# A change to a kernel

A Trainium2 kernel in raw Bass. Each change is traced through the code before it is run; then its result is given, and at the end why.

## The inputs

From the reference program:

~~~python
D_MODEL = 1024
BATCH = 1
SEQ = 512
DEPTH = 1
D_A = D_MODEL
K_A = 3
D_B = D_MODEL
K_B = 31
N_MEM = 256
N_HEADS = 4
HEAD_DIM = D_MODEL // N_HEADS
D_ATT = N_HEADS * HEAD_DIM
N_BRANCH = 3
D_FF = 2816
K_F = 3
EPS = 1e-6
IN_SPLITS = (3 * D_A, 3 * D_A + 2 * D_B, 3 * D_A + 2 * D_B + D_ATT)
D_IN = 3 * D_A + 2 * D_B + D_ATT + N_BRANCH * D_MODEL
N_MIXERS = 4
NEG = -1e30
BIG = 1e30
T5_BUCKETS = 32
T5_MAX_DIST = 128
ATTN_HEADS = 16
HEAD_DIM_2 = D_MODEL // ATTN_HEADS
KV_HEADS = 4
GQA = ATTN_HEADS // KV_HEADS
Q_BLOCK = 128
SWA_WINDOW = 128
RWKV_HEAD = 64
RWKV_HEADS = D_MODEL // RWKV_HEAD
RWKV_LORA_W = 64
RWKV_LORA_A = 64
RWKV_GN_EPS = 64e-5
NSA_CMP_LEN = 32
NSA_CMP_STRIDE = 16
NSA_CMP_HIDDEN = 128
NSA_SEL_LEN = 64
NSA_TOPK = 16
NSA_WINDOW = 512
NSA_SEL_QCHUNK = 64
LRU_WIDTH = 1280
LRU_BLOCKS = 16
LRU_BLOCK = LRU_WIDTH // LRU_BLOCKS
LRU_C = 8.0
CONV_WIDTH = 4
_drawn_inputs = setup_inputs
def setup_inputs(seed=0):
    out = dict(first_inputs(seed))
    for name, value in second_inputs(seed + 1).items():
        if name != "x":
            out[name + "_2"] = value
    return out
def setup_inputs(seed=0):
    import zlib
    import numpy as np
    out = dict(_drawn_inputs(seed))
    spreads = {}
    factors = {'norm_mix_g': 2.859,
     'norm_mem_g': 8.0,
     'b_gate': 8.0,
     'conv_b_bias': 4.177,
     'ln_b_g': 7.733,
     'ln_b_b': 8.0,
     'norm_ffn_g': 4.333,
     'norm_final_g': 2.913,
     'norm_g_2': 5.023,
     'a_sinks_2': 33.825}
    for name, (base, spread) in spreads.items():
        noise = np.random.default_rng([zlib.crc32(name.encode()), seed]).standard_normal(out[name].shape)
        drawn = base * np.exp(spread * noise) if base else spread * noise
        out[name] = __import__('jax').numpy.asarray(drawn.astype(out[name].dtype))
    for name, factor in factors.items():
        out[name] = (out[name] * factor).astype(out[name].dtype)
    return out
~~~

## The kernel

This version passes the check below. Parts that the changes do not touch are left out, as marked.

~~~python
from contextlib import ExitStack
import concourse.bass as bass
from concourse import mybir
F32 = mybir.dt.float32
F32R = mybir.dt.float32r
ALU = mybir.AluOpType
ACT = mybir.ActivationFunctionType
AX_X = mybir.AxisListType.X
P = 128
SEQ = 512
D = 1024
KT = D // P
MEM = 256
TAPS = 31
F_TILES = 22
HEADS_A, HEADS_B, KV_B = 4, 16, 4
# ... lines 17 to 20 left out
SLOTS = 4
R_KV = 0
R_LONG = 4
R_Q = 8
R_SHORT = 10
# ... lines 26 to 31 left out
R_QKV = 47
R_Z = 50
R_LAST = 52
ROUNDS = 54
DOWN_SKIPS = 4
# ... lines 37 to 41 left out
LN_MEAN = 4
LN_CENTRE = {5: (0, 1), 6: (2, 3), 7: (4, 5), 8: (6, 7)}
# ... lines 44 to 49 stand in the diff
                  ("gate_b", 3 * KT), ("short_w", 3 * KT), ("g_ffn", KT), ("ffn_w", 3 * 2 * F_TILES),
                  ("g_final", KT), ("g_second", KT), ("g_last", KT), ("sinks", HEADS_B)):
# ... lines 52 to 55 left out
def build(nc, weights, x, mem, params, consts, table, onehot, out):
    with ExitStack() as ctx:
        base = 16512
        top = [0]
        def sb(name, shape, dt, kb=None):
            n = 4
            for v in shape[1:]:
                n *= v
            if kb is None:
                at = TEMPS + top[0]
                top[0] += (n + 31) // 32 * 32
            else:
                at = int(kb * 1024)
            return nc.alloc_sbuf_tensor_at(name, shape, dt, offset=base + at)
        TEMPS = 185 * 1024
        def sem(name):
            return ctx.enter_context(nc.semaphore(name))
# ... lines 73 to 77 left out
        long_u = sb("long_u", [P, KT, SEQ + 1], F32, 80)
# ... lines 79 to 102 left out
        q2 = sb("q2", [P, KT, SEQ], F32, 129)
        k2 = sb("k2", [P, 2, SEQ], F32, 145)
# ... lines 105 to 113 stand in the diff
        sw_probs = [probs, sb("sw_probs1", [P, 4, 2 * P], F32, 169)]
        sw_probs_t = [probs_t, sb("sw_probs_t1", [P, 2, SEQ], F32, 173)]
        par = sb("par", [P, N_PARAMS], F32)
# ... lines 117 to 124 stand in the diff
        stat_col = sb("stat_col", [P, 8], F32)
        root_col = sb("root_col", [P, 8], F32)
        small = sb("small", [P, 6, 4], F32)
        sw_small = [small, sb("sw_small1", [P, 6, 4], F32), sb("sw_small2", [P, 6, 4], F32)]
        sw_probs.append(gate.rearrange("p a (b c) -> p (a b) c", b=2))
        gain2 = sb("gain2", [P, KT], F32)
        assert TEMPS + top[0] + base <= 229344, TEMPS + top[0] + base - 229344
        short_c = gate[:, 0, :]
        short_t = gate[:, 1, :]
# ... lines 134 to 140 stand in the diff
        neg_sb = sb("neg_sb", [HEADS_B, 3 * P], F32, 70)
        ones, ident = ones_sb[:, :], ident_sb[:, :]
        def col(name, j):
            return par[:, bass.ds(j + PARAMS[name], 1)]
        acc = ctx.enter_context(nc.psum_tensor("acc", [P, SLOTS, SEQ], F32))
        side = ctx.enter_context(nc.psum_tensor("side", [P, 4, SEQ], F32))
# ... lines 147 to 151 left out
        unit_done = sem("unit_done")
        taken = [sem(f"result_taken{s}") for s in range(SLOTS)]
# ... lines 154 to 157 left out
        pads_set = sem("pads_set")
# ... lines 159 to 168 left out
        act_low = sem("act_low")
        conv_step = sem("conv_step")
# ... lines 171 to 177 left out
        mean_done = sem("mean_done")
        mean_read = sem("mean_read")
# ... lines 180 to 207 left out
        gained_cleared = sem("gained_cleared")
# ... lines 209 to 222 left out
        sw_turned = sem("sw_turned")
        sw_turned_act = sem("sw_turned_act")
# ... lines 225 to 237 stand in the diff
        def older(step):
            return sum(1 for t in range(step) if t % 8 >= 2)
# ... lines 240 to 248 stand in the diff
            for i in range(2):
                sp.dma_start(mem_in[:, 4 * i:4 * i + 4, :], mem[:, 4 * i:4 * i + 4, :]).then_inc(mem_landed[i], 16)
# ... lines 251 to 260 left out
                sp.dma_start(out[:, j, :], result[:, j, :]).then_inc(stored, 16)
            sp.wait_ge(stored, 16 * KT)
# ... lines 263 to 269 stand in the diff
            pool.dma_start(table_sb[:, :], table).then_inc(tables_landed, 16)
            pool.dma_start(onehot_sb[:, :], onehot[0:32, :]).then_inc(tables_landed, 16)
# ... lines 272 to 282 left out
        def _(act):
            def round_high(m, s):
# ... lines 285 to 288 left out
                act.activation(w_high[:, s, :], raw[s][:, :], ACT.Copy).then_inc(weight_high, 1)
            def ahead(m, s):
                round_high(m + (s + 2) // 4, (s + 2) % 4)
# ... lines 292 to 321 left out
            for m in range(R_KV, R_LONG):
                for s in range(SLOTS):
# ... lines 324 to 330 left out
                    elif s % 2 == 1:
                        act.wait_ge(unit_done, 4 * m + s + 1)
                        at = 4 * P * (m - 2) + 2 * P * (s // 2)
                        for t in range(2):
                            act.activation(v_mem[:, t, at:at + 2 * P], acc[:, s - 1 + t, 0:2 * P], ACT.Copy)\
                               .then_inc(taken[s - 1 + t], 1)
# ... lines 337 to 345 left out
            with act.Fori(R_Q, R_SHORT) as m:
                for s in range(SLOTS):
                    ahead(m, s)
                    act.wait_ge(unit_done, 4 * m + (s + 1))
                    act.activation(q[:, 4 * m + (s - 4 * R_Q), :], acc[:, s, :], ACT.Copy,
                                   scale=1.0 / 16).then_inc(taken[s], 1)
            def attend(head, stage):
                if stage == 1:
                    act.wait_ge(scores_done, head + 1)
                    act.wait_ge(row_max, head + 1)
                    for t in range(4):
# ... lines 357 to 367 stand in the diff
                           .then_inc(o_high_done, 1)
            def short_body(i):
                for e in range(12):
                    m, s, tile, what = 3 * i + (R_SHORT + e // 4), e % 4, 4 * i + e // 3, e % 3
                    ahead(m, s)
                    attend(2 * i + e // 6, e % 6)
                    if what == 0:
                        act.wait_ge(unit_done, 4 * m + (s + 1))
                        at_least(act, short_step, 4 * tile - 3)
                        if tile == 0:
                            act.wait_ge(taken[1], R_SHORT)
                        act.activation(short_c, acc[:, s, :], ACT.Copy).then_inc(taken[s], 1)
                    if what == 2:
                        act.wait_ge(short_step, 4 * tile + 4)
                        act.activation(ya_high[:, tile, :], part[:, e // 3 % 2, :], ACT.Copy)\
# ... lines 383 to 388 stand in the diff
                    if s % 2 == 1:
                        gate_of(m, s // 2, col("gate_b", 2 * m + (s // 2 - 2 * first + KT * branch)))
                    if extra:
                        extra(m, s)
            def merge_high(m, s):
                if s % 2 == 1:
                    j = 2 * m + (s // 2 - 2 * R_MIX_B)
                    act.wait_ge(merge_done, j + (KT + 1))
                    act.activation(m_high[:, j, :], merged[:, j, :], ACT.Copy).then_inc(merged_high, 1)
            with act.Fori(R_MIX_A, R_MIX_C) as m:
                mix_round(m, R_MIX_A, 0)
            def ln_work(m, s):
# ... lines 401 to 406 left out
                for k in LN_TILES.get(i, ()):
                    act.wait_ge(ln_scaled, k + 1)
                    act.activation(part[:, k % 2, :], part[:, k % 2, :], ACT.Silu, bias=col("ln_b", k),
                                   scale=col("ln_g", k)).then_inc(ln_silu, 1)
                    act.wait_ge(ln_silu, k + 1)
                    act.activation(yb_high[:, k, :], part[:, k % 2, :], ACT.Copy).then_inc(ln_high, 1)
            for m in range(R_MIX_C, R_MIX_B):
                mix_round(m, R_MIX_C, 2, ln_work)
            with act.Fori(R_MIX_B, R_OUT) as m:
                mix_round(m, R_MIX_B, 1, merge_high)
            def residual_round(m, first, norm, src):
# ... lines 418 to 424 stand in the diff
                residual_round(m, R_OUT, N_FFN, x1)
            root(N_FFN)
            high_tiles(2 * KT, h_high, SEQ)
            def up_round(m):
                for s in range(SLOTS):
                    ahead(m, s)
# ... lines 431 to 433 left out
                    act.wait_ge(unit_done, 4 * m + (s + 1))
                    at_least(act, ffn_mul, 2 * m + (half - 2 * R_UP - 1))
                    act.activation(ffn_y[s], acc[:, s, :], ACT.Copy, scale=col("ffn_w", w)).then_inc(ffn_first, 1)
                    if s % 2 == 1:
                        act.wait_ge(taken[s - 1], m + 1)
                        act.activation(ffn_y[s - 1], ffn_y[s - 1], ACT.Silu).then_inc(ffn_silu, 1)
                        act.wait_ge(ffn_mul, j + 1)
                        act.activation(f_high[:, j, :], part[:, half, :], ACT.Copy).then_inc(ffn_high, 1)
# ... lines 442 to 444 left out
            def down_body(i):
                for e in range(12):
                    m, s, n = 3 * i + (R_DOWN + e // 4), e % 4, 4 * i + e // 3
                    ahead(m, s)
                    if e % 3 == 2:
                        act.wait_ge(taken[e // 3], i + (R_DOWN + 1))
# ... lines 451 to 458 left out
            act.activation(root_col[:, 4:8], stat_col[:, 4:8], ACT.Sqrt, scale=float(D)).then_inc(root2_done, 1)
            root(N_FINAL)
            high_tiles(3 * KT, xn_high, SEQ)
            for m in range(R_QKV, R_QKV + 2):
                for s in range(SLOTS):
                    ahead(m, s)
                    act.wait_ge(unit_done, 4 * m + s + 1)
                    act.activation(q2[:, 4 * (m - R_QKV) + s, :], acc[:, s, :], ACT.Copy, scale=1.0 / 8)\
                       .then_inc(taken[s], 1)
            m = R_QKV + 2
            for s in range(SLOTS):
# ... lines 470 to 472 left out
                act.wait_ge(unit_done, 4 * m + s + 1)
                if s < 2:
                    act.activation(k2[:, s, :], acc[:, s, :], ACT.Copy).then_inc(taken[s], 1)
                else:
                    for t in range(2):
# ... lines 478 to 488 stand in the diff
                act.wait_ge(sw_minus, step + 1)
                act.wait_ge(sw_step, 6 * step + 6)
                for r in range(4):
# ... lines 492 to 512 stand in the diff
            for m in range(R_LAST, ROUNDS):
                residual_round(m, R_LAST, N_LAST, x3)
            root(N_LAST)
        @block.tensor
        def _(pe):
            def product(m, s, moving, width=SEQ, blocks=range(KT), bank=None, first=True, last=True,
                        used=None, ready=None):
# ... lines 520 to 526 stand in the diff
                    for w, v in ((w_high, 0), (w_high, 1), (w_low, 0)):
                        mm = pe.matmul(acc[:, bank, 0:width], w[:, s, b * P:(b + 1) * P], moving[v][:, k, :],
                                       start=first and b == 0 and w is w_high and v == 0,
                                       stop=last and b == len(blocks) - 1 and w is w_low)
                mm.then_inc(unit_done, 1)
# ... lines 532 to 538 stand in the diff
                        for w, v in ((w_high, 0), (w_high, 1), (w_low, 0)):
                            mm = pe.matmul(acc[:, s + i, 0:width], w[:, s + i, k * P:(k + 1) * P],
                                           moving[v][:, k, :], start=k == 0 and w is w_high and v == 0,
                                           stop=k == KT - 1 and w is w_low)
                        if k == KT - 1:
                            mm.then_inc(unit_done, 1)
# ... lines 545 to 551 stand in the diff
                    for k in range(KT):
                        for v, w in ((0, w_high), (0, w_low), (1, w_high)):
                            mm = pe.matmul(acc[:, s + t // half, at:at + 2 * P], still[v][:, k, t * P:(t + 1) * P],
                                           w[:, s:s + 2, k * P:(k + 1) * P], start=k == 0 and v == 0 and w is w_high,
                                           stop=k == KT - 1 and v == 1)
                mm.then_inc(unit_done, 2)
            def total(norm, width):
                pe.wait_ge(square_added, KT * (norm + 1))
                for t in range(width // P):
                    mm = pe.matmul(side[:, 3, t:t + 1], sum_sq[:, t * P:(t + 1) * P], ones[:, 0:1],
                                   start=True, stop=True)
                mm.then_inc(stat_done, 1)
            def spread(norm, width):
                pe.wait_ge(root_done, norm + 1)
                for t in range(width // P):
                    mm = pe.matmul(side[:, 3, t * P:(t + 1) * P], root_col[:, t:t + 1].broadcast_to((P, P)), ident,
                                   start=True, stop=True)
                mm.then_inc(rstd_ready, 1)
# ... lines 570 to 575 left out
            for s in range(2, SLOTS):
                product(0, s, memory, MEM)
            total(N_X, SEQ)
            for s in range(SLOTS):
                product(1, s, memory, MEM)
                if s == 1:
                    spread(N_X, SEQ)
# ... lines 583 to 590 stand in the diff
                if stage == 0:
                    for s in range(SLOTS):
                        pe.wait_ge(taken[s], R_SHORT)
                    at_least(pe, o_low_done, 2 * head)
                    for t in range(4):
                        for d in range(2):
                            mm = pe.matmul(side[:, t // 2, MEM * (t % 2):MEM * (t % 2) + MEM],
# ... lines 598 to 604 stand in the diff
                    for t in range(4):
                        for b in range(2):
# ... lines 607 to 613 stand in the diff
                        for b in range(2):
                            mm = pe.matmul(side[:, d, :], v_mem[:, b, (2 * head + d) * P:(2 * head + d + 1) * P],
                                           probs_t[:, b, :], start=b == 0, stop=b == 1)
                    mm.then_inc(pv_done, 1)
# ... lines 618 to 626 left out
            with pe.Fori(R_MIX_A, R_MIX_C) as m:
                mix_round(m, (ya_high, ya_low))
            pe.wait_ge(o_low_done, KT)
            for m in range(R_MIX_C, R_MIX_B):
                for s in range(SLOTS):
                    product(m, s, h if s % 2 == 0 else (o_high, o_low))
# ... lines 633 to 639 stand in the diff
                        spread(N_LN, SEQ)
            product(R_MIX_B, 0, h)
            product(R_MIX_B, 1, (yb_high, yb_low), ready=(ln_low, 0))
            product(R_MIX_B, 2, h)
            product(R_MIX_B, 3, (yb_high, yb_low))
            with pe.Fori(R_MIX_B + 1, R_OUT) as m:
# ... lines 646 to 659 left out
            def down_body(i):
                for e in range(12):
                    m, s = 3 * i + (R_DOWN + e // 4), e % 4
                    blocks = (range(0, 8), range(8, 15), range(15, 22))[e % 3]
# ... lines 664 to 674 left out
            for t in range(SEQ // P):
                mm = pe.matmul(side[:, 2, t:t + 1], sum_gained[:, t * P:(t + 1) * P], ones[:, 0:1],
                               start=True, stop=True)
            mm.then_inc(gained_stat, 1)
            pe.wait_ge(root2_done, 1)
            for t in range(SEQ // P):
                mm = pe.matmul(side[:, 2, t * P:(t + 1) * P], root_col[:, 4 + t:5 + t].broadcast_to((P, P)), ident,
                               start=True, stop=True)
            mm.then_inc(rstd2_ready, 1)
            xn = (xn_high, xn_low)
            two(R_QKV, 0, xn, (act_low, 3 * KT))
            spread(N_FINAL, SEQ)
            for s in range(2, SLOTS):
                product(R_QKV, s, xn)
            for s in range(SLOTS):
                product(R_QKV + 1, s, xn)
# ... lines 691 to 699 stand in the diff
            def scores(step):
                g, p, at, n, blocks = window_of(step)
                at_least(pe, sw_step, 6 * (step - 2) + 4)
                for r in range(4):
                    mm = pe.matmul(side[:, 2 * (step % 2) + r // 2, MEM * (r % 2) + P * blocks[0]:MEM * (r % 2) + MEM],
                                   q2[at:at + 64, 4 * p + r, n * P:(n + 1) * P],
                                   k2[at:at + 64, p, (n - 1 + blocks[0]) * P:(n + 1) * P], start=True, stop=True)
                mm.then_inc(sw_scores, 1)
            def turn(step):
                blocks = window_of(step)[4]
                pe.wait_ge(sw_ready, step + 1)
                at_least(pe, sw_turned_act, step)
                at_least(pe, sw_turned_dve, older(step))
                for b in blocks:
                    for r in range(4):
# ... lines 715 to 740 stand in the diff
                product(R_LAST, s, (o2_high, o2_low))
            for s in range(SLOTS):
                product(R_LAST + 1, s, (o2_high, o2_low))
# ... lines 744 to 746 left out
        def _(dve):
# ... lines 748 to 753 left out
            def ahead(m, s):
                take_low(m + (s + 2) // 4, (s + 2) % 4)
# ... lines 756 to 772 left out
            def scale_tile(first, k, src, gain, width):
                dve.scalar_tensor_tensor(part[:, k % 2, 0:width], src, col(gain, k), side[:, 3, 0:width],
                                         ALU.mult, ALU.mult).then_inc(scaled, 1)
            def low_tile(first, k, high, low, width):
                dve.wait_ge(act_high, first + k + 1)
                dve.tensor_tensor(low[:, k, :], part[:, k % 2, 0:width], high[:, k, :].bitcast(F32), ALU.subtract)\
                   .then_inc(act_low, 1)
            def scale_all(norm, first, src, gain, high, low, width):
                dve.wait_ge(rstd_ready, norm + 1)
                for k in range(KT):
                    at_least(dve, act_low, first + k - 1)
                    scale_tile(first, k, src[:, k, :], gain, width)
                    if k:
                        low_tile(first, k - 1, high, low, width)
                low_tile(first, KT - 1, high, low, width)
            taps = list(range(1, TAPS)) + [0]
            def conv(tile, ops):
# ... lines 790 to 803 stand in the diff
                        dve.scalar_tensor_tensor(conv_acc[:, shift:SEQ], long_u[:, tile, 1:SEQ + 1 - shift], w,
                                                 conv_acc[:, shift:SEQ], ALU.mult, ALU.add).then_inc(conv_step, 1)
# ... lines 806 to 812 stand in the diff
            dve.wait_ge(par_landed, 48)
            mean_square(N_MEM, MEM)
# ... lines 815 to 817 left out
            for m in range(R_KV, R_LONG):
# ... lines 819 to 830 left out
            with dve.Fori(R_LONG, R_Q) as m:
                for s in range(SLOTS):
                    ahead(m, s)
                    if s % 2 == 1:
                        half = s // 2
                        dve.wait_ge(taken[s - 1], m + 1)
                        dve.wait_ge(unit_done, 4 * m + (s + 1))
                        dve.tensor_tensor(long_u[:, 2 * m + (half - 2 * R_LONG), 1:SEQ + 1], acc[:, s, :],
                                          gate[:, half, :], ALU.mult).then_inc(taken[s], 1)
            dve.wait_ge(pads_set, 2)
            for s in (1, 3):
                dve.wait_ge(taken[s], R_Q)
# ... lines 843 to 851 left out
            def attend(head, stage):
                if stage == 1:
                    dve.wait_ge(scores_done, head + 1)
                    dve.tensor_reduce(small[:, 0, :], side[:, 0:2, :].rearrange("p a (b c) -> p (a b) c", b=2),
                                      AX_X, ALU.max, negate=True).then_inc(row_max, 1)
                if stage == 2:
                    dve.wait_ge(exp_done, 4 * head + 4)
                    dve.reciprocal(small[:, 2, :], small[:, 1, :]).then_inc(recip_rows, 1)
                    dve.wait_ge(recip_rows, head + 1)
# ... lines 861 to 871 stand in the diff
                        dve.tensor_tensor(o_low[:, 2 * head + d, :], side[:, d, :],
                                          o_high[:, 2 * head + d, :].bitcast(F32), ALU.subtract)\
                           .then_inc(o_low_done, 1)
            def short_body(i):
                for e in range(12):
# ... lines 877 to 881 left out
                    if what == 1:
                        dve.wait_ge(taken[(s - 1) % 4], m + (1 if s else 0))
                        dve.wait_ge(unit_done, 4 * m + (s + 1))
                        at_least(dve, short_step, n)
                        dve.tensor_tensor(short_t, acc[:, s, :], short_c, ALU.mult).then_inc(short_step, 1)
# ... lines 887 to 889 left out
                        for shift in (1, 2):
# ... lines 891 to 894 left out
                            ins.then_inc(short_step if shift == 1 else taken[s], 1)
                    if what == 2:
                        dve.wait_ge(unit_done, 4 * m + (s + 1))
                        dve.wait_ge(taken[(s - 1) % 4], m + (1 if s else 0))
                        at_least(dve, short_low, tile - 1)
                        dve.tensor_tensor(part[:, t % 2, :], acc[:, s, :], short_y, ALU.mult).then_inc(short_step, 1)
                        dve.wait_ge(short_step, n + 4)
                        dve.memset(small[:, 5, 0:1], 0.0).then_inc(taken[s], 1)
                        dve.wait_ge(short_high, tile + 1)
                        dve.tensor_tensor(ya_low[:, tile, :], part[:, t % 2, :], ya_high[:, tile, :].bitcast(F32),
                                          ALU.subtract).then_inc(short_low, 1)
# ... lines 906 to 911 stand in the diff
                    if s % 2 == 1:
                        half = s // 2
                        j = 2 * m + (half - 2 * first)
                        dve.wait_ge(taken[s - 1], m + 1)
                        dve.wait_ge(unit_done, 4 * m + (s + 1))
                        if kind == 0:
                            dve.tensor_tensor(merged[:, j, :], acc[:, s, :], gate[:, half, :], ALU.mult)\
                               .then_inc(taken[s], 1)
                        else:
# ... lines 921 to 926 left out
                            dve.memset(small[:, 5, 0:1], 0.0).then_inc(taken[s], 1)
# ... lines 928 to 933 left out
            def ln_work(m, s):
                i = 4 * (m - R_MIX_C) + s
                if i <= CONV_ENDS:
                    rest = steps * KT - 8 * CONV_Q - CONV_SHORT - 16 * CONV_A
# ... lines 938 to 948 stand in the diff
                if i == LN_ROOT:
# ... lines 950 to 982 left out
            def up_round(m):
                for s in range(SLOTS):
# ... lines 985 to 990 left out
                    dve.scalar_tensor_tensor(y[:, 1:SEQ], acc[:, s, 0:SEQ - 1], col("ffn_w", w + 1), y[:, 1:SEQ],
                                             ALU.mult, ALU.add).then_inc(ffn_step, 1)
                    dve.wait_ge(ffn_step, 4 * m + (s + 1 - 4 * R_UP))
                    dve.scalar_tensor_tensor(y[:, 2:SEQ], acc[:, s, 0:SEQ - 2], col("ffn_w", w), y[:, 2:SEQ],
                                             ALU.mult, ALU.add).then_inc(taken[s], 1)
                    if s % 2 == 1:
                        dve.wait_ge(taken[s], m + 1)
                        dve.wait_ge(ffn_silu, j + 1)
                        at_least(dve, ffn_low, j - 1)
                        dve.tensor_tensor(part[:, half, :], ffn_y[s - 1], y, ALU.mult).then_inc(ffn_mul, 1)
# ... lines 1001 to 1006 left out
            def down_body(i):
                for e in range(12):
                    m, s, n = 3 * i + (R_DOWN + e // 4), e % 4, 4 * i + e // 3
                    ahead(m, s)
                    if e % 3 == 2:
                        dve.wait_ge(unit_done, 4 * m + (s + 1))
                        dve.tensor_tensor(x2[:, n, :], acc[:, e // 3, :], x1[:, n, :], ALU.add)\
                           .then_inc(taken[e // 3], 1)
# ... lines 1015 to 1024 stand in the diff
            dve.tensor_tensor(gain2[:, :], g_final, g_second, ALU.mult).then_inc(gain2_done, 1)
            down_body(0)
            dve.wait_ge(strip_done, 1)
            dve.tensor_tensor(strip[:, :], side[0:HEADS_B, 2, 0:3 * P], neg_sb[:, :], ALU.add).then_inc(strip_ready, 1)
# ... lines 1029 to 1034 left out
            dve.scalar_tensor_tensor(stat_col[:, 4:8], stat_col[:, 0:4], EPS * D, side[:, 2, 0:4],
                                     ALU.mult, ALU.add).then_inc(second_step, 1)
# ... lines 1037 to 1042 left out
            for k in range(KT):
                at_least(dve, act_low, 3 * KT + k - 1)
                dve.scalar_tensor_tensor(part[:, k % 2, :], x2[:, k, :], gain2[:, k:k + 1], side[:, 2, :],
                                         ALU.mult, ALU.mult).then_inc(scaled, 1)
# ... lines 1047 to 1053 stand in the diff
                    if k == 0:
                        continue
                    if k == 1:
                        dve.wait_ge(rstd_ready, N_FINAL + 1)
                    if k <= KT:
                        k -= 1
                        dve.scalar_tensor_tensor(y_res[:, k, :], x2[:, k, :], col("g_final", k), side[:, 3, :],
                                                 ALU.mult, ALU.mult).then_inc(y_ready, 1)
            dve.wait_ge(bias_landed, 16)
            def biased(step):
# ... lines 1064 to 1068 left out
                for r in range(4):
                    at = MEM * (r % 2)
# ... lines 1071 to 1077 left out
                dve.tensor_scalar(sm[:, 0, :], sm[:, 5, :], -1.0, None, ALU.mult).then_inc(sw_minus, 1)
                dve.tensor_tensor(sm[:, 2, :], sink, sm[:, 5, :], ALU.subtract).then_inc(sw_step, 1)
            def normalised(step):
# ... lines 1081 to 1083 left out
                dve.tensor_tensor(sm[:, 4, :], sm[:, 1, :], sm[:, 2, :], ALU.add).then_inc(sw_sum, 1)
                dve.wait_ge(sw_sum, step + 1)
                dve.reciprocal(sm[:, 4, :], sm[:, 4, :]).then_inc(sw_recip, 1)
                dve.wait_ge(sw_recip, step + 1)
                dve.tensor_tensor(pr[:, :, lo:], pr[:, :, lo:],
# ... lines 1089 to 1094 stand in the diff
            def gated_low_of(k):
                dve.wait_ge(gated_high, k + 1)
                dve.tensor_tensor(o2_low[:, k, :], part[:, k % 2, :], o2_high[:, k, :].bitcast(F32), ALU.subtract)\
                   .then_inc(gated_low, 1)
            biased(0)
# ... lines 1100 to 1112 stand in the diff
                    gated_low_of(GATE_EARLY[step - 1])
                if step in GATE_EARLY:
                    gate_tile(GATE_EARLY[step])
# ... lines 1116 to 1126 left out
            for k in range(KT):
                dve.scalar_tensor_tensor(result[:, k, :], x3[:, k, :], col("g_last", k), side[:, 3, :],
                                         ALU.mult, ALU.mult).then_inc(result_ready, 1)
# ... lines 1130 to 1201 left out
~~~

## The check

Each version is built for the chip and then run in the instruction-level simulator with its race detector on. The run must end, and the outputs must be finite and agree with the reference within bounds. A version can fail by a data race, a semaphore race, a deadlock, NaN or inf, wrong values, a read of memory that it has not written, or a refusal by the build. The simulator fills memory that was never written with NaN and refuses most reads of bytes that still belong to an earlier tile.

## Change 1, to the kernel above

~~~diff
--- before.py
+++ after.py
@@ -44,6 +44,7 @@
 LN_TOTAL = 9
 LN_ROOT = 10
 LN_TILES = {11: (0, 1), 12: (2, 3), 13: (4, 5), 14: (6, 7)}
+Z_BANK = 3
 PARAMS = {}
 _at = 0
 for _name, _n in (("g_mix", KT), ("g_mem", KT), ("long_w", KT * TAPS), ("long_b", KT), ("ln_g", KT), ("ln_b", KT),
@@ -105,9 +106,9 @@
         v2 = sb("v2", [P, 4, 2 * P], F32, 149)
         z = sb("z", [P, KT, SEQ], F32, 153)
         o2 = sb("o2", [P, KT, SEQ], F32, 48)
-        o2_high = sb("o2_high", [P, KT, SEQ], F32R, 97)
-        o2_low = sb("o2_low", [P, KT, SEQ], F32R, 113)
-        x3 = sb("x3", [P, KT, SEQ], F32, 129)
+        o2_high = sb("o2_high", [P, KT, SEQ], F32R, 129)
+        o2_low = sb("o2_low", [P, KT, SEQ], F32R, 48)
+        x3 = sb("x3", [P, KT, SEQ], F32, 97)
         result = sb("result", [P, KT, SEQ], F32, 153)
         probs = sb("probs", [P, 4, 2 * P], F32, 177)
         probs_t = sb("probs_t", [P, 2, SEQ], F32, 181)
@@ -117,8 +118,9 @@
         ones_sb = sb("ones_sb", [P, P], F32)
         ident_sb = sb("ident_sb", [P, P], F32, 96.25)
         gate = sb("gate", [P, 2, SEQ], F32)
-        conv_acc = sb("conv_acc", [P, SEQ], F32)
-        conv_sum = sb("conv_sum", [P, SEQ], F32)
+        convs = sb("convs", [P, 2, SEQ], F32)
+        conv_acc, conv_sum = convs[:, 0, :], convs[:, 1, :]
+        sw_probs_t.append(convs)
         part = sb("part", [P, 2, SEQ], F32)
         square = sb("square", [P, 2, SEQ], F32)
         sum_sq = sb("sum_sq", [P, SEQ], F32)
@@ -134,7 +136,7 @@
         short_y = square[:, 0, :]
         mean = conv_sum
         sum_gained = conv_sum
-        ffn_y = [gate[:, 0, :], gate[:, 1, :], conv_acc[:, :], conv_sum[:, :]]
+        ffn_y = [gate[:, 0, :], gate[:, 1, :], conv_acc, conv_sum]
         strip = sb("strip", [HEADS_B, 3 * P], F32, 64)
         table_sb = sb("table_sb", [32, HEADS_B], F32, 66)
         onehot_sb = sb("onehot_sb", [32, 3 * P], F32, 68)
@@ -225,13 +227,18 @@
         sw_turned_dve = sem("sw_turned_dve")
         sw_pv = sem("sw_pv")
         sw_out = sem("sw_out")
+        z_silu = sem("z_silu")
         gated = sem("gated")
         gated_high = sem("gated_high")
         gated_low = sem("gated_low")
         result_ready = sem("result_ready")
         stored = sem("stored")
-        def uses(m):
-            return m - DOWN_SKIPS if isinstance(m, int) and m >= R_QKV else m
+        def uses(m, s):
+            if not isinstance(m, int) or m < R_QKV:
+                return m
+            if m < R_LAST:
+                return m - DOWN_SKIPS
+            return R_Z - DOWN_SKIPS + m - R_LAST + (KT if s == Z_BANK else 0)
         def at_least(eng, s, n):
             if not isinstance(n, int) or n > 0:
                 eng.wait_ge(s, n)
@@ -240,9 +247,9 @@
         GATE_EARLY = {10: 0, 11: 1, 12: 2, 13: 3}
         def take_window(act, it):
             p, n = it // 4, it % 4
-            act.wait_ge(sw_pv, 2 * it + 2)
+            act.wait_ge(sw_pv, it + 1)
             act.activation(o2[:, 4 * p:4 * p + 4, n * P:(n + 1) * P],
-                           acc[:, 2 + it % 2, :].rearrange("p (r c) -> p r c", r=4), ACT.Copy).then_inc(sw_out, 1)
+                           acc[:, 2, :].rearrange("p (r c) -> p r c", r=4), ACT.Copy).then_inc(sw_out, 1)
         block = ctx.enter_context(nc.Block())
         @block.sync
         def _(sp):
@@ -263,7 +270,7 @@
         @block.gpsimd
         def _(pool):
             pool.memset(long_u[:, :, 0:1], 0.0).then_inc(pads_set, 1)
-            pool.memset(conv_sum[:, :], 0.0).then_inc(pads_set, 1)
+            pool.memset(conv_sum, 0.0).then_inc(pads_set, 1)
             pool.wait_ge(ln_low, KT)
             pool.dma_start(x1[:, :, :], x).then_inc(x_again, 16)
             pool.wait_ge(unit_done, 4 * R_DOWN)
@@ -357,11 +364,12 @@
                         act.activation(probs[:, t, :], side[:, t // 2, MEM * (t % 2):MEM * (t % 2) + MEM], ACT.Exp,
                                        bias=small[:, 0, t:t + 1], accum_out=small[:, 1, t:t + 1])\
                            .then_inc(exp_done, 1)
-                if stage == 3:
+                if stage == 4:
                     act.wait_ge(probs_turned, head + 1)
                     at_least(act, pv_done, head)
                     act.activation(probs_t[:, 0, :], side[:, 2, :], ACT.Copy).then_inc(turned_act, 1)
-                if stage == 5:
+                if stage == 0 and head:
+                    head -= 1
                     act.wait_ge(pv_done, head + 1)
                     for d in range(2):
                         act.activation(o_high[:, 2 * head + d, :], side[:, d, :], ACT.Copy)\
@@ -383,6 +391,7 @@
                            .then_inc(short_high, 1)
             for i in range(2):
                 short_body(i)
+            attend(HEADS_A, 0)
             def mix_round(m, first, branch, extra=None):
                 for s in range(SLOTS):
                     ahead(m, s)
@@ -418,7 +427,7 @@
                 for s in range(SLOTS):
                     ahead(m, s)
                     n = 4 * m + (s - 4 * first)
-                    act.wait_ge(taken[s], uses(first) + 1 + (m - first))
+                    act.wait_ge(taken[s], uses(first, s) + 1 + (m - first))
                     at_least(act, square_added, n + (KT * norm - 1))
                     act.activation(square[:, s % 2, :], src[:, n, :], ACT.Square).then_inc(squared, 1)
             with act.Fori(R_OUT, R_UP) as m:
@@ -478,11 +487,6 @@
                         act.activation(v2[:, 2 * t:2 * t + 2, :],
                                        acc[:, 2 + t, :].rearrange("p (a c) -> p a c", a=2), ACT.Copy)\
                            .then_inc(taken[2 + t], 1)
-            for m in range(R_Z, R_LAST):
-                for s in range(SLOTS):
-                    ahead(m, s)
-                    act.wait_ge(unit_done, 4 * m + s + 1)
-                    act.activation(z[:, 4 * (m - R_Z) + s, :], acc[:, s, :], ACT.Silu).then_inc(taken[s], 1)
             def exps(step):
                 lo = 0 if step % 8 >= 2 else P
                 pr, sm = sw_probs[step % 3], sw_small[step % 3]
@@ -492,21 +496,34 @@
                     act.activation(pr[:, r, lo:], pr[:, r, lo:], ACT.Exp, bias=sm[:, 0, r:r + 1],
                                    accum_out=sm[:, 1, r:r + 1]).then_inc(sw_exp, 1)
                 act.activation(sm[:, 2, :], sm[:, 2, :], ACT.Exp).then_inc(sw_exp, 1)
+            def silus(tiles):
+                for k in tiles:
+                    act.activation(z[:, k, :], z[:, k, :], ACT.Silu).then_inc(z_silu, 1)
             for step in range(3):
                 exps(step)
             for step in range(2 * KT):
+                if step % 2 == 0:
+                    ahead(R_Z + step // 8, step // 2 % 4)
                 act.wait_ge(sw_turned, step + 1)
-                at_least(act, sw_pv, step - 1)
-                act.activation(sw_probs_t[step % 2][:, 1, :], acc[:, 1, :], ACT.Copy).then_inc(sw_turned_act, 1)
-                if step % 2 == 1 and step > 1:
-                    take_window(act, step // 2 - 1)
+                at_least(act, sw_pv, (step - 3) // 2 + 1)
+                act.activation(sw_probs_t[step % 3][:, 1, :], acc[:, 1, :], ACT.Copy).then_inc(sw_turned_act, 1)
                 if step + 3 < 2 * KT:
                     exps(step + 3)
+                if step % 2 == 1:
+                    j = step // 2
+                    act.wait_ge(unit_done, 4 * R_Z + j + 1)
+                    act.activation(z[:, j, :], acc[:, Z_BANK, :], ACT.Copy).then_inc(taken[Z_BANK], 1)
+                    act.wait_ge(taken[Z_BANK], uses(R_Z, 0) + j + 1)
+                    if j:
+                        take_window(act, j - 1)
+                if step == min(GATE_EARLY) - 1:
+                    silus(range(4))
                 if step in GATE_EARLY:
                     k = GATE_EARLY[step]
                     act.wait_ge(gated, k + 1)
                     act.activation(o2_high[:, k, :], part[:, k % 2, :], ACT.Copy).then_inc(gated_high, 1)
             take_window(act, KT - 1)
+            silus(range(4, KT))
             for k in range(4, KT):
                 act.wait_ge(gated, k + 1)
                 act.activation(o2_high[:, k, :], part[:, k % 2, :], ACT.Copy).then_inc(gated_high, 1)
@@ -520,7 +537,7 @@
                 bank = s if bank is None else bank
                 pe.wait_ge(weight_low, 4 * m + (s + 1))
                 if first:
-                    at_least(pe, taken[bank], uses(m) if used is None else used)
+                    at_least(pe, taken[bank], uses(m, bank) if used is None else used)
                 for b, k in enumerate(blocks):
                     if ready:
                         pe.wait_ge(ready[0], ready[1] + k + 1)
@@ -532,7 +549,7 @@
             def two(m, s, moving, ready, width=SEQ):
                 for i in range(2):
                     pe.wait_ge(weight_low, 4 * m + (s + i + 1))
-                    at_least(pe, taken[s + i], uses(m))
+                    at_least(pe, taken[s + i], uses(m, s + i))
                 for k in range(KT):
                     pe.wait_ge(ready[0], ready[1] + k + 1)
                     for i in range(2):
@@ -545,7 +562,7 @@
             def rows(m, s, still, tiles):
                 pe.wait_ge(weight_low, 4 * m + (s + 2))
                 for i in range(2):
-                    at_least(pe, taken[s + i], uses(m))
+                    at_least(pe, taken[s + i], uses(m, s + i))
                 half = tiles // 2
                 for t in range(tiles):
                     at = 2 * P * (t % half)
@@ -583,8 +600,10 @@
             for m in range(R_KV + 2, R_LONG):
                 for s in (0, 2):
                     rows(m, s, memory, 2)
-            pe.wait_ge(act_low, 2 * KT)
-            with pe.Fori(R_LONG, R_SHORT) as m:
+            two(R_LONG, 0, h, (act_low, KT))
+            for s in range(2, SLOTS):
+                product(R_LONG, s, h)
+            with pe.Fori(R_LONG + 1, R_SHORT) as m:
                 for s in range(SLOTS):
                     product(m, s, h)
             def attend(head, stage):
@@ -598,7 +617,7 @@
                                            q[:, 2 * head + d, t * P:(t + 1) * P], k_mem[:, 2 * head + d, :],
                                            start=d == 0, stop=d == 1)
                     mm.then_inc(scores_done, 1)
-                if stage == 2:
+                if stage == 3:
                     pe.wait_ge(probs_ready, 4 * head + 4)
                     at_least(pe, turned_act, head)
                     at_least(pe, turned_dve, head)
@@ -607,7 +626,7 @@
                             mm = pe.transpose(side[:, 2 + b, t * P:(t + 1) * P], probs[:, t, b * P:(b + 1) * P],
                                               ident)
                     mm.then_inc(probs_turned, 1)
-                if stage == 4:
+                if stage == 5:
                     pe.wait_ge(turned_act, head + 1)
                     pe.wait_ge(turned_dve, head + 1)
                     for d in range(2):
@@ -633,7 +652,7 @@
                     i = 4 * (m - R_MIX_C) + s
                     if i == LN_MEAN:
                         pe.wait_ge(conv_step, 32 * KT)
-                        pe.matmul(side[:, 2, :], ones, conv_sum[:, :], start=True, stop=True).then_inc(mean_done, 1)
+                        pe.matmul(side[:, 2, :], ones, conv_sum, start=True, stop=True).then_inc(mean_done, 1)
                     if i == LN_TOTAL:
                         total(N_LN, SEQ)
                     if i == LN_ROOT:
@@ -691,9 +710,6 @@
             for s in range(2):
                 product(R_QKV + 2, s, xn)
             rows(R_QKV + 2, 2, xn, 4)
-            for m in range(R_Z, R_LAST):
-                for s in range(SLOTS):
-                    product(m, s, xn)
             def window_of(step):
                 g, n = 2 * (step // 8) + step % 2, step % 8 // 2
                 return g, g // 2, 64 * (g % 2), n, (0, 1) if n else (1,)
@@ -715,26 +731,31 @@
                         mm = pe.transpose(acc[:, b, r * P:(r + 1) * P], sw_probs[step % 3][:, r, b * P:(b + 1) * P],
                                           ident)
                 mm.then_inc(sw_turned, 1)
-            def outputs(step):
-                g, p, at, n, blocks = window_of(step)
-                pe.wait_ge(sw_turned_act, step + 1)
-                at_least(pe, sw_turned_dve, older(step + 1))
-                at_least(pe, sw_out, step // 2 - 1)
+            def outputs(it):
+                step = 2 * it
+                n, blocks = window_of(step)[3:]
+                pe.wait_ge(sw_turned_act, step + 2)
+                at_least(pe, sw_turned_dve, older(step + 2))
+                at_least(pe, sw_out, it)
                 for b in blocks:
-                    mm = pe.matmul(acc[at:at + 64, 2 + step // 2 % 2, :], v2[:, n - 1 + b, g * 64:(g + 1) * 64],
-                                   sw_probs_t[step % 2][:, b, :], start=b == blocks[0], stop=b == 1)
+                    for e in range(2):
+                        g, _, at = window_of(step + e)[:3]
+                        mm = pe.matmul(acc[at:at + 64, 2, :], v2[:, n - 1 + b, g * 64:(g + 1) * 64],
+                                       sw_probs_t[(step + e) % 3][:, b, :], start=b == blocks[0], stop=b == 1)
                 mm.then_inc(sw_pv, 1)
             for s in range(SLOTS):
-                pe.wait_ge(taken[s], uses(R_Z))
+                pe.wait_ge(taken[s], uses(R_Z, s))
             for step in range(3):
                 scores(step)
-            for s in range(SLOTS):
-                pe.wait_ge(taken[s], uses(R_LAST))
             for step in range(2 * KT):
                 turn(step)
+                if step % 2 == 0:
+                    j = step // 2
+                    product(R_Z + j // 4, j % 4, xn, bank=Z_BANK, used=uses(R_Z, 0) + j)
                 if step + 3 < 2 * KT:
                     scores(step + 3)
-                outputs(step)
+                if step % 2 == 1:
+                    outputs(step // 2)
             pe.wait_ge(sw_out, KT)
             two(R_LAST, 0, (o2_high, o2_low), (gated_low, 0))
             for s in range(2, SLOTS):
@@ -790,14 +811,14 @@
                 for n in ops:
                     if n == TAPS:
                         dve.wait_ge(conv_step, 32 * tile + n)
-                        dve.tensor_tensor(conv_sum[:, :], conv_sum[:, :], long_u[:, tile, 1:SEQ + 1], ALU.add)\
+                        dve.tensor_tensor(conv_sum, conv_sum, long_u[:, tile, 1:SEQ + 1], ALU.add)\
                            .then_inc(conv_step, 1)
                         continue
                     shift = taps[n]
                     w = col("long_w", TAPS * tile + (TAPS - 1 - shift))
                     if n == 0:
                         at_least(dve, conv_step, 32 * tile)
-                        dve.tensor_scalar(conv_acc[:, :], long_u[:, tile, 0:SEQ], w, col("long_b", tile),
+                        dve.tensor_scalar(conv_acc, long_u[:, tile, 0:SEQ], w, col("long_b", tile),
                                           ALU.mult, ALU.add).then_inc(conv_step, 1)
                     elif shift:
                         dve.wait_ge(conv_step, 32 * tile + n)
@@ -806,7 +827,7 @@
                     else:
                         dve.wait_ge(conv_step, 32 * tile + n)
                         dve.scalar_tensor_tensor(long_u[:, tile, 1:SEQ + 1], long_u[:, tile, 1:SEQ + 1], w,
-                                                 conv_acc[:, :], ALU.mult, ALU.add).then_inc(conv_step, 1)
+                                                 conv_acc, ALU.mult, ALU.add).then_inc(conv_step, 1)
             dve.memset(sum_sq[:, :], 0.0).then_inc(sum_cleared, 1)
             for k in range(KT):
                 add_square(N_MEM, k, k % 2, MEM)
@@ -861,11 +882,12 @@
                     for t in range(4):
                         dve.tensor_scalar(probs[:, t, :], probs[:, t, :], small[:, 2, t:t + 1], None, ALU.mult)\
                            .then_inc(probs_ready, 1)
-                if stage == 3:
+                if stage == 4:
                     dve.wait_ge(probs_turned, head + 1)
                     at_least(dve, pv_done, head)
                     dve.tensor_copy(probs_t[:, 1, :], side[:, 3, :]).then_inc(turned_dve, 1)
-                if stage == 5:
+                if stage == 0 and head:
+                    head -= 1
                     dve.wait_ge(pv_done, head + 1)
                     for d in range(2):
                         dve.wait_ge(o_high_done, 2 * head + (d + 1))
@@ -906,6 +928,7 @@
                     conv_by(8 * CONV_Q + (12 * i + e + 1) * CONV_SHORT // 24)
             for i in range(2):
                 short_body(i)
+            attend(HEADS_A, 0)
             def mix_round(m, first, kind, extra=None):
                 for s in range(SLOTS):
                     ahead(m, s)
@@ -938,11 +961,11 @@
                     conv_by(steps * KT - rest * (CONV_ENDS - i) // (CONV_ENDS + 1))
                 if i == LN_MEAN:
                     dve.wait_ge(mean_done, 1)
-                    dve.tensor_scalar(mean[:, :], side[:, 2, :], 1.0 / D, None, ALU.mult).then_inc(mean_read, 1)
+                    dve.tensor_scalar(mean, side[:, 2, :], 1.0 / D, None, ALU.mult).then_inc(mean_read, 1)
                     dve.wait_ge(mean_read, 1)
                 if i in LN_CENTRE:
                     for k in LN_CENTRE[i]:
-                        dve.tensor_tensor(long_u[:, k, 1:SEQ + 1], long_u[:, k, 1:SEQ + 1], mean[:, :],
+                        dve.tensor_tensor(long_u[:, k, 1:SEQ + 1], long_u[:, k, 1:SEQ + 1], mean,
                                           ALU.subtract).then_inc(centred, 1)
                     for k in LN_CENTRE[i]:
                         add_square(N_LN, k, k % 2)
@@ -1015,10 +1038,10 @@
                         add_square(N_FINAL, n, e // 3 % 2)
                         dve.wait_ge(gained_squared, n + 1)
                         at_least(dve, gained_added, n)
-                        dve.tensor_tensor(sum_gained[:, :], sum_gained[:, :], gate[:, e // 3 % 2, :], ALU.add)\
+                        dve.tensor_tensor(sum_gained, sum_gained, gate[:, e // 3 % 2, :], ALU.add)\
                            .then_inc(gained_added, 1)
             dve.wait_ge(ffn_mul, F_TILES)
-            dve.memset(sum_gained[:, :], 0.0).then_inc(gained_cleared, 1)
+            dve.memset(sum_gained, 0.0).then_inc(gained_cleared, 1)
             dve.wait_ge(gained_cleared, 1)
             g_final = par[:, PARAMS["g_final"]:PARAMS["g_final"] + KT]
             g_second = par[:, PARAMS["g_second"]:PARAMS["g_second"] + KT]
@@ -1047,7 +1070,7 @@
                 if k:
                     low_tile(3 * KT, k - 1, xn_high, xn_low, SEQ)
             low_tile(3 * KT, KT - 1, xn_high, xn_low, SEQ)
-            for m in range(R_QKV, R_LAST):
+            for m in range(R_QKV, R_Z):
                 for s in range(SLOTS):
                     ahead(m, s)
                     k = 4 * (m - R_QKV) + s
@@ -1089,6 +1112,7 @@
                                   sm[:, 4, :].unsqueeze(2).broadcast_to((P, 4, 2 * P - lo)), ALU.mult)\
                    .then_inc(sw_ready, 1)
             def gate_tile(k):
+                dve.wait_ge(z_silu, k + 1)
                 dve.wait_ge(sw_out, 4 * (k // 4) + 4)
                 at_least(dve, gated_low, k - 1)
                 dve.tensor_tensor(part[:, k % 2, :], o2[:, k, :], z[:, k, :], ALU.mult).then_inc(gated, 1)
@@ -1100,13 +1124,13 @@
             biased(1)
             normalised(0)
             biased(2)
-            for s in range(SLOTS):
-                dve.wait_ge(taken[s], uses(R_LAST))
             for step in range(2 * KT):
+                if step % 2 == 0:
+                    ahead(R_Z + step // 8, step // 2 % 4)
                 if step % 8 >= 2:
                     dve.wait_ge(sw_turned, step + 1)
-                    at_least(dve, sw_pv, step - 1)
-                    dve.tensor_copy(sw_probs_t[step % 2][:, 0, :], acc[:, 0, :]).then_inc(sw_turned_dve, 1)
+                    at_least(dve, sw_pv, (step - 3) // 2 + 1)
+                    dve.tensor_copy(sw_probs_t[step % 3][:, 0, :], acc[:, 0, :]).then_inc(sw_turned_dve, 1)
                 if step + 1 < 2 * KT:
                     normalised(step + 1)
                 if step - 1 in GATE_EARLY:
~~~

### Trace

1. The diff in order.
   - Z_BANK = 3 is added. o2_high moves to 129 KB, o2_low to 48, x3 to 97. conv_acc and conv_sum become halves of convs, which also becomes sw_probs_t[2].
   - Semaphore z_silu is new; `uses` takes (m, s). take_window reads acc bank 2 only.
   - Cross attention: turning goes to stages 3/4, PV to 5, and the o copies to stage 0 of the next head, with a final `attend(HEADS_A, 0)`.
   - The R_Z rounds leave their own loops and run in bank 3 inside the 16 window steps; Silu runs later, in place on z.
   - R_LONG starts with `two`. `outputs` covers two steps per call. Several starting waits on taken go. The DVE round loop ends at R_Z.

2. Addresses. o2_high, 129..145 KB, lies on q2. Tile k covers q2[:, k]. `scores` reads q2[:, 4p + r], p = step // 8, so tiles 0..3 serve steps 0..7. o2_high tile 0 is written at ACT step 10 after gated 1, which follows sw_out 4, hence sw_pv 4, hence PE outputs(3) at step 7, after all scores of steps 0..7. Tiles 4..7 are written after gated 5, behind sw_out 8. No early overwrite.

3. o2_low at 48 is o2 itself. For tile k, `gate_tile` reads o2[:, k] and increments gated; ACT waits for it, writes o2_high and increments gated_high; only then does DVE write o2_low[:, k]. The early tiles 0..3 are p = 0 tiles, while windows still being taken (it = 4..7) write o2[:, 4:8]. The overlay is closed tile by tile. x3 at 97..113 clears ident, which ends at 96.75. The xn lines are left out; x3 is first written from R_LAST products, after the last xn product, so an xn at 97 would be dead by then.

4. convs is [P, 2, SEQ], the same bytes as the two tensors it replaces. ffn_y[2], ffn_y[3] and sum_gained become slices of convs, sliced as gate's halves already are. Is sum_gained dead before window step 2 writes convs? PE reads it before gained_stat, and the normalisation of xn depends on that chain; step 2 is far behind. On steps with n = 0, block 0 is neither written nor read, since blocks is (1,). No unwritten read.

5. Counts of taken. At R_Z all banks stand at 50 - 4 = 46. Product j waits taken[3] >= 46 + j; ACT copies z and raises it to 47 + j, then waits for that value. After j = 7 it is 54. `uses(R_LAST, s)` gives 46 for s < 3 and 46 + 0 + 8 = 54 for s = 3; R_LAST + 1 gives 47 and 55. residual_round waits for 47/48 and 55/56. These agree. unit_done runs 201..208 over the eight products, and 208 = 4 * R_LAST.

6. Weights. `ahead(R_Z + step // 8, step // 2 % 4)` at step 2j prepares unit 202 + j; PE uses unit 200 + j at step 2j. Units 200 and 201 come from the preceding round on DVE, with s = 2, 3 (ACT's `ahead` there is left out). Slot reuse requires unit 198 + j, issued two products earlier. The last preparation is unit 209, R_LAST slot 1, and residual_round continues from there.

7. Is z read on ACT before its copy lands? `act.wait_ge(taken[Z_BANK], uses(R_Z, 0) + j + 1)` follows each copy. silus(0..3) runs at step 9, when j = 4 has been waited for; silus(4..7) runs after j = 7. DVE waits z_silu k + 1. The self-wait is a fence: the Trainium skill's Vector engine page warns that a same-engine read after a write needs a semaphore. It is present.

8. The ring of three sw_probs_t. Writing at step t replaces step t - 3, read by outputs((t - 3) // 2), so sw_pv (t - 3) // 2 + 1. t = 0, 1, 2 give -1, 0, 0, no wait. t = 3 and 4 need 1; outputs(0) is at PE step 1. t = 15 needs 7, outputs(6) at PE step 13. All reachable and sufficient.

9. outputs(it) reads buffers 2it % 3 and (2it + 1) % 3 after sw_turned_act 2it + 2 and older(2it + 2). It writes partitions 0..63 and 64..127 of bank 2. Do the interleaved starts clear each other's bits? The PSUM page of the Trainium skill states that the zero region is bank times written quadrants, so the halves are independent. sw_out >= it guards the single bank against take_window(it - 1).

10. Deadlock by hand at step 2it + 1. PE issues turn and scores(step + 3), then waits sw_out it. ACT copies the turned block (sw_pv it, from the previous outputs), runs exps(step + 3), whose scores are already issued, waits for unit 201 + it, issued at step 2it, then runs take_window(it - 1) with sw_pv it. No cycle. At step 9 j = 4 gives sw_out 4, then silus; DVE's gate_tile(0) at step 10 has both, and ACT step 10 gets gated 1. The end takes window 7 after outputs(7).

11. Removed PE products: what now orders scores(1), writing side banks 2 and 3, after DVE's y_res reads of side[:, 3]? `rows(R_QKV + 2, 2, ...)` waits weight_low 200, unit 199, taken low by DVE at unit 197, k = 9. y_res tile 7 is done at k = 8, just before it on DVE. The skill's PSUM page calls the VectorE queue strict FIFO, though FIFO start alone is not completion; the earlier full-width read also precedes a waiting, later DVE instruction whose increment PE awaits. The margin is narrow but ordered through that chain.

12. The removed DVE waits on taken guarded banks 0 and 1; DVE now reads bank 0 only after sw_turned, and PE itself waits for all four banks at 46 before scores and turns.

13. Cross attention. PE's scores for head h wait o_low_done 2h, now supplied by ACT and DVE at stage 0 of h. ACT there needs pv_done h, issued by PE at e = 5 or 11. Banks 0, 1 are reused only afterwards. Stage 3 turns after probs_ready from stage 2; stage 4 copies; stage 5 multiplies. The last `attend(4, 0)` handles head 3 and brings o_low_done to 8 = KT, which PE awaits before R_MIX_C. Side bank 2 is next used at LN_MEAN, later.

14. R_LONG: `two` waits act_low 9..16 tile by tile, adds 2 to unit_done and uses two separate banks; slots 2, 3 follow, and the loop starts at R_LONG + 1. The later products inherit act_low 16.

15. Forecast: no fault stands. The riskiest new access is PE's scores(1) over side[:, 3]; weight_low 200, taken after y_res tile 7, closes it. The remaining doubt is the left-out placement of xn and y_res. The version should pass.

Verdict before the run: it passes the check (chance of passing: 80 in 100).

### Result

The version passed the check.

## Why change 1 passed

A near version read memory that it had not written, or went out of bounds:

~~~text
RuntimeError: Attempt to read data for sbuf tensor xn_high_80 (id: 37) accessed memory that's potentially conflicting with
  - o2_high_87 (line 70, 
~~~

From that version to this one:

~~~diff
--- before.py
+++ after.py
@@ -107,7 +107,7 @@
         z = sb("z", [P, KT, SEQ], F32, 153)
         o2 = sb("o2", [P, KT, SEQ], F32, 48)
-        o2_high = sb("o2_high", [P, KT, SEQ], F32R, 97)
-        o2_low = sb("o2_low", [P, KT, SEQ], F32R, 113)
-        x3 = sb("x3", [P, KT, SEQ], F32, 129)
+        o2_high = sb("o2_high", [P, KT, SEQ], F32R, 129)
+        o2_low = sb("o2_low", [P, KT, SEQ], F32R, 48)
+        x3 = sb("x3", [P, KT, SEQ], F32, 97)
         result = sb("result", [P, KT, SEQ], F32, 153)
         probs = sb("probs", [P, 4, 2 * P], F32, 177)
~~~

The weak place is xn. This change moves the eight `R_Z` products into the window loop: `product(R_Z + j // 4, j % 4, xn, bank=Z_BANK, ...)` runs at PE steps 0, 2, ... 14. ACT writes `o2_high` from step 10, and `turn(12)` waits for `sw_turned_act` 12, an ACT increment issued after that write. Products 6 and 7 therefore read xn after tile 0 has been written.

The near version put `o2_high` at 97 KB. Its message names `xn_high` being read on memory that conflicts with `o2_high`, so the two tensors share bytes there; the declaration of `xn_high` is not printed. In the code before the change, all xn products preceded the windows' gating.

Now `o2_high` at 129 covers `q2`. Tile 0 waits for `gated`, whose `gate_tile` waits for `sw_out` 4, after the scores that read `q2` tiles 0 to 3. Tiles 4 to 7 wait for `sw_out` 8. `o2_low` replaces `o2` tile by tile, after `dve.wait_ge(gated_high, k + 1)`. `x3`, now at 97, comes from the `R_LAST` products, behind every xn product in PE order.

The deciding rule comes from the message: most reads of bytes another tensor has taken are refused, this matmul operand's among them. The pass is a simulator result; a chip was not run.

The trace in hindsight. The forecast was right. Steps 2 and 3 decided it: `q2` and `o2` are dead tile by tile, and `x3` comes "after the last xn product". Step 12 is wrong in one clause: the removed DVE loop waited on `taken` of all four slots, not on "banks 0 and 1", and those counts also marked the Silu writes of `z`, which `dve.wait_ge(z_silu, k + 1)` now covers. Its conclusion stands. The emphasis was off: step 15 names scores(1) as the riskiest access, while the near version broke on `o2_high` over `xn_high`, an overlap that step 2 never weighs. Step 3 rested on the unprinted placement of xn, and steps 4 and 6 partly on left-out lines. The pass settles the stated doubt about where xn and `y_res` lie, for the simulator. Recounted: `taken` 46 and 54, units 201 to 208, and `weight_low` 200 all agree.

To carry over. When products move later into a loop, list every tensor that shares bytes with their operands and check that its first write follows the last moved read; check each new overlay tile by tile.
